# A change to a kernel

A Trainium2 kernel in Tile. Each change is traced through the code before it is run; then its result is given, and at the end why.

## The inputs

From the reference program:

~~~python
D_MODEL = 1024
BATCH = 1
SEQ = 1024
DEPTH = 1
DEC_BATCH = 1
DEC_SEQ = 1024
PAST_LEN = 128
HEAD_DIM = 64
N_DIFF_HEADS = 4
DIFF_V_DIM = 2 * HEAD_DIM
N_DIL_HEADS = 8
DIL_PATTERNS = ((128, 1), (512, 4), (2048, 16))
D_FF = 4 * D_MODEL
Q_BLOCK = 128
EPS = 1e-5
DIFF_QK_W = N_DIFF_HEADS * 2 * HEAD_DIM
DIFF_V_W = N_DIFF_HEADS * DIFF_V_DIM
DIL_W = N_DIL_HEADS * HEAD_DIM
IN_W = 2 * DIFF_QK_W + DIFF_V_W + 3 * DIL_W
MIX_W = DIFF_V_W + DIL_W
kernel_name = "hymba_diff_dilated_encoder"
_drawn_inputs = setup_inputs
def setup_inputs(seed: int = 0) -> dict:
    key = jax.random.key(seed)
    ks = jax.random.split(key, 12)
    f32 = jnp.float32
    def gain(k, shape):
        return 1.0 + 0.02 * jax.random.normal(k, shape, f32)
    return {
        "x_prompt": jax.random.normal(ks[0], (BATCH, SEQ, D_MODEL), f32),
        "x_sample": jax.random.normal(ks[1], (DEC_BATCH, DEC_SEQ, D_MODEL), f32),
        "g_mix": gain(ks[2], (DEPTH, D_MODEL)),
        "w_in": jax.random.normal(ks[3], (DEPTH, D_MODEL, IN_W), f32) * D_MODEL ** -0.5,
        "lam_qk": 0.1 * jax.random.normal(ks[4], (DEPTH, 4, HEAD_DIM), f32),
        "g_diff": gain(ks[5], (DEPTH, N_DIFF_HEADS, DIFF_V_DIM)),
        "g_dil": gain(ks[6], (DEPTH, DIL_W)),
        "w_out": jax.random.normal(ks[7], (DEPTH, MIX_W, D_MODEL), f32) * MIX_W ** -0.5,
        "g_mlp": gain(ks[8], (DEPTH, D_MODEL)),
        "w_up": jax.random.normal(ks[9], (DEPTH, D_MODEL, D_FF), f32) * D_MODEL ** -0.5,
        "w_down": jax.random.normal(ks[10], (DEPTH, D_FF, D_MODEL), f32) * D_FF ** -0.5,
        "g_final": gain(ks[11], (D_MODEL,)),
    }
def setup_inputs(seed=0):
    import zlib
    import numpy as np
    out = dict(_drawn_inputs(seed))
    spreads = {}
    factors = {'lam_qk': 27.191, 'g_diff': 21.194, 'g_dil': 16.638, 'g_mlp': 10.297, 'g_final': 7.965}
    for name, (base, spread) in spreads.items():
        noise = np.random.default_rng([zlib.crc32(name.encode()), seed]).standard_normal(out[name].shape)
        drawn = base * np.exp(spread * noise) if base else spread * noise
        out[name] = __import__('jax').numpy.asarray(drawn.astype(out[name].dtype))
    for name, factor in factors.items():
        out[name] = (out[name] * factor).astype(out[name].dtype)
    return out
~~~

## The kernel

This version passes the check below. Parts that the changes do not touch are left out, as marked.

~~~python
import math
from contextlib import ExitStack
import numpy as np
import concourse.bass as bass
import concourse.tile as tile
from concourse import mybir
from concourse.masks import make_identity
from concourse._compat import with_exitstack
F32 = mybir.dt.float32
F32R = mybir.dt.float32r
F16 = mybir.dt.float16
AF = mybir.ActivationFunctionType
ALU = mybir.AluOpType
P = 128
S = 1024
HS = 512
D = 1024
ND = D // P
NB = S // P
NH_A = 4
NH_B = 8
FF = 4096
FC = 256
NFC = FF // FC
EPS = 1e-5
PAUSE = 1.5
LAM_INIT = 0.8 - 0.6 * math.exp(0.0)
PATTERNS = ((128, 1), (512, 4), (2048, 16))
NC = 4
NA = S // NC
HB = P // 2
SW = S + 7 * P
NEG = -1.0e30
BIG = 3.0e38
G_MIX, G_MLP, G_FIN, G_DIFF, G_DIL = 0, 8, 16, 24, 28
@with_exitstack
def hymba_layer(ctx: ExitStack, tc: tile.TileContext, xT0, xT1, gains, lam_qk,
                w_in, w_out, w_up, w_down, strip_a, strip_b, perms, sels, out0, out1):
    nc = tc.nc
    PSUM = bass.MemoryType.PSUM
    DRAM = bass.MemoryType.DRAM
    xTs, outs = (xT0, xT1), (out0, out1)
    cp = ctx.enter_context(tc.tile_pool(name="const", bufs=1))
    dr = ctx.enter_context(tc.tile_pool(name="dram", bufs=1, space=DRAM))
    hp = ctx.enter_context(tc.tile_pool(name="h", bufs=32))
    big = ctx.enter_context(tc.tile_pool(name="big", bufs=8))
    qp = ctx.enter_context(tc.tile_pool(name="q", bufs=12))
    kp = ctx.enter_context(tc.tile_pool(name="k", bufs=4))
    wp = ctx.enter_context(tc.tile_pool(name="w", bufs=4))
    vp = ctx.enter_context(tc.tile_pool(name="v", bufs=3))
    sp = ctx.enter_context(tc.tile_pool(name="strip", bufs=1))
    wt = ctx.enter_context(tc.tile_pool(name="wt", bufs=5))
    lp = ctx.enter_context(tc.tile_pool(name="ln", bufs=2))
    st = ctx.enter_context(tc.tile_pool(name="stat", bufs=8))
    psS = ctx.enter_context(tc.tile_pool(name="psS", bufs=2, space=PSUM))
    psT = ctx.enter_context(tc.tile_pool(name="psT", bufs=2, space=PSUM))
    psO = ctx.enter_context(tc.tile_pool(name="psO", bufs=1, space=PSUM))
    psP = ctx.enter_context(tc.tile_pool(name="psP", bufs=1, space=PSUM))
    all_banks = [(psT, "pst"), (psP, "psp"), (psT, "pst"), (psO, "pso")]
    count = [0]
    def bank(*which):
        which = which or all_banks
        count[0] += 1
        pool, name = which[count[0] % len(which)]
        return pool.tile([P, HS], F32, name=name, tag=name)
    bT, bO, bP = (psT, "pst"), (psO, "pso"), (psP, "psp")
    ident = cp.tile([P, P], F32, name="ident")
    make_identity(nc, ident)
    ones = cp.tile([P, P], F32, name="ones")
    nc.vector.memset(ones, 1.0)
    perm_a = cp.tile([P, P], F32, name="perm_a")
    nc.sync.dma_start(out=perm_a, in_=perms[0])
    perm_b = cp.tile([P, P], F32, name="perm_b")
    nc.sync.dma_start(out=perm_b, in_=perms[1])
    sel = cp.tile([P, 2, NC], F32, name="sel")
    nc.sync.dma_start(out=sel, in_=sels)
    sel_i, sel_c = sel[:, 0], sel[:, 1]
    eps = cp.tile([P, 1], F32, name="eps")
    nc.vector.memset(eps, EPS)
    g = cp.tile([P, 32], F32, name="g")
    nc.sync.dma_start(out=g, in_=gains)
    g_diff = cp.tile([P, NH_A], F32, name="g_diff")
    nc.vector.tensor_scalar(out=g_diff, in0=g[:, G_DIFF:G_DIFF + NH_A],
                            scalar1=1.0 - LAM_INIT, scalar2=None, op0=ALU.mult)
    lq = lp.tile([P, 4, 64], F32, name="ln", tag="ln")
    nc.sync.dma_start(out=lq, in_=lam_qk.rearrange("(o a) b -> o a b", o=1).broadcast_to((P, 4, 64)))
    lpr = lp.tile([P, 2, 64], F32, name="ln", tag="ln")
    ld = cp.tile([P, 2], F32, name="ld")
# ... lines 89 to 91 left out
    le = cp.tile([P, 2], F32, name="le")
    nc.scalar.activation(out=le, in_=ld, func=AF.Exp)
    lm = cp.tile([P, 1], F32, name="lm")
    nlam = cp.tile([P, 1], F32, name="nlam")
    nc.vector.tensor_sub(out=lm, in0=le[:, 1:2], in1=le[:, 0:1])
    nc.vector.tensor_scalar(out=nlam, in0=lm, scalar1=-LAM_INIT, scalar2=None, op0=ALU.add)
    def b2f(t):
        return t.bitcast(F32)
    def split(src, hi, lo, lo_engine):
        nc.scalar.copy(out=hi, in_=src)
        lo_engine.tensor_sub(out=lo, in0=src, in1=b2f(hi))
    def load(src, where=None):
        pool, tag, bufs = where or (wp, "raw", 2)
        t = pool.tile([P, HS], F32, name=tag, tag=tag, bufs=bufs)
        nc.sync.dma_start(out=t, in_=src)
        return t
    def wsplit(src):
        raw = load(src)
        hi = wp.tile([P, HS], F32R, name="whi", tag="whi")
        lo = wp.tile([P, HS], F32R, name="wlo", tag="wlo")
        split(raw, hi, lo, nc.gpsimd)
        return hi, lo
    def rstd(sq, n):
        ps = bank(bP)
        nc.tensor.matmul(out=ps, lhsT=ones, rhs=sq, start=True, stop=True)
        r = lp.tile([P, HS], F32, name="ln", tag="ln")
        nc.scalar.activation(out=r, in_=ps, func=AF.Sqrt, bias=eps[:, 0:1], scale=1.0 / n)
        nc.vector.reciprocal(out=r, in_=r)
        return r
    def add_square(acc, t, clamp=False):
        first = acc is None
        sq = lp.tile([P, HS], F32, name="ln", tag="ln") if first else t
        nc.scalar.activation(out=sq, in_=t, func=AF.Square)
        if clamp:
            nc.vector.tensor_scalar(out=sq, in0=sq, scalar1=BIG, scalar2=None, op0=ALU.min)
        if not first:
            nc.vector.tensor_add(out=acc, in0=acc, in1=sq)
        return sq if first else acc
    def norm_split(t, gcol, r, lo_engine=nc.vector):
        nc.vector.scalar_tensor_tensor(out=t, in0=t, scalar=gcol, in1=r, op0=ALU.mult, op1=ALU.mult)
        hi = hp.tile([P, HS], F32R, name="h", tag="h")
        lo = hp.tile([P, HS], F32R, name="h", tag="h")
        split(t, hi, lo, lo_engine)
        return hi, lo
    def norm_steps(src, n, gcols, out, where=None):
        state = {"acc": None}
        def square(d):
            state["acc"] = add_square(state["acc"], load(src(d), where))
        def finish():
            state["r"] = rstd(state["acc"], n)
        def scale(d):
            out.append(norm_split(load(src(d), where), gcols[d], state["r"]))
        k = len(gcols)
        return [(0.6, lambda d=d: square(d)) for d in range(k)] + [(4.0, finish)] + \
               [(1.2, lambda d=d: scale(d)) for d in range(k)]
    def mm3(ps, terms):
        n = len(terms)
        for i, (wh, wl, xh, xl) in enumerate(terms):
            nc.tensor.matmul(out=ps, lhsT=wh, rhs=xh, start=i == 0, stop=False)
            nc.tensor.matmul(out=ps, lhsT=wh, rhs=xl, start=False, stop=False)
            nc.tensor.matmul(out=ps, lhsT=wl, rhs=xh, start=False, stop=i == n - 1)
    def halves(t, hf):
        return t[:, hf * HS:(hf + 1) * HS]
    wlist, wdone = [], []
    def weight(n):
        while len(wdone) <= min(n + 1, len(wlist) - 1):
            wdone.append([wsplit(halves(wlist[len(wdone)], i)) for i in range(2)])
        return wdone[n]
    def project_steps(x, n, hf, banks, evac):
        state = {}
        def part(d):
            if d == 0:
                state["ps"] = bank(*banks)
            w = weight(n)
            (wh, wl), (xh, xl) = w[d // 4], x[hf][d]
            e = slice(d % 4 * P, (d % 4 + 1) * P)
            for i, (l, r) in enumerate(((wh, xh), (wh, xl), (wl, xh))):
                nc.tensor.matmul(out=state["ps"], lhsT=l[:, e], rhs=r, start=d == 0 and i == 0, stop=d == ND - 1 and i == 2)
        return [(0.65, lambda d=d: part(d)) for d in range(ND)] + [(PAUSE, lambda: evac(state["ps"]))]
    yd = [dr.tile([ND, P, S], F32, name=f"yd{s}") for s in range(2)]
    rd = [dr.tile([2, P, HS], F32, name=f"rd{s}") for s in range(2)]
    od = [dr.tile([8, P, S], F32, name=f"od{s}") for s in range(2)]
    LO, HI = slice(0, 64), slice(64, 128)
    def q_steps(x, n, banks, q):
        def evac(ps):
            t4 = [qp.tile([P, HS], F32R, name="q", tag="q") for _ in range(4)]
            for m, (own, oth) in enumerate(((LO, HI), (HI, LO))):
                h, l = t4[2 * m:2 * m + 2]
                nc.scalar.activation(out=h[own], in_=ps[own], func=AF.Copy, scale=-0.125)
                nc.vector.scalar_tensor_tensor(out=l[own], in0=ps[own], scalar=-0.125,
                                               in1=b2f(h)[own], op0=ALU.mult, op1=ALU.subtract)
                nc.sync.dma_start(out=b2f(h)[oth], in_=b2f(h)[own])
                nc.sync.dma_start(out=b2f(l)[oth], in_=b2f(l)[own])
            for j in range(4):
                q[j].append(t4[j])
        return [st_ for hf in range(2) for st_ in project_steps(x, n, hf, banks, evac)]
    def k_steps(x, n, banks, k):
        def evac(ps, hf):
            if hf == 0:
                k.extend(kp.tile([P, S], F32R, name="k", tag="k") for _ in range(2))
            for m, (own, oth) in enumerate(((LO, HI), (HI, LO))):
                t = halves(k[m], hf)
                nc.scalar.copy(out=t[own], in_=ps[own])
                nc.vector.tensor_sub(out=t[oth], in0=ps[own], in1=b2f(t)[own])
        return [st_ for hf in range(2) for st_ in project_steps(x, n, hf, banks, lambda ps, hf=hf: evac(ps, hf))]
    def vT_steps(x, n, banks, vT):
        def evac(ps, hf):
            if hf == 0:
                vT.append(kp.tile([P, S], F32, name="vT", tag="k"))
            nc.scalar.copy(out=halves(vT[0], hf), in_=ps)
        return [st_ for hf in range(2) for st_ in project_steps(x, n, hf, banks, lambda ps, hf=hf: evac(ps, hf))]
    def v_steps(srcs, v, heads, banks):
        def four(b):
            ps = bank(*banks)
            n = len(srcs[b:b + 4])
            for j, src in enumerate(srcs[b:b + 4]):
                nc.tensor.transpose(out=ps[:, j * P:(j + 1) * P], in_=src(), identity=ident)
            pv = ps[:, :n * P].rearrange("p (j h e) -> p j h e", j=n, h=heads)
            vv = v[0].rearrange("p j (h c e) -> p j h c e", h=heads, c=2)[:, b:b + n]
            for h in range(heads):
                nc.scalar.copy(out=vv[:, :, h, 0, :], in_=pv[:, :, h, :])
                nc.vector.tensor_sub(out=vv[:, :, h, 1, :], in0=pv[:, :, h, :], in1=b2f(vv)[:, :, h, 0, :])
        def new():
            v.append(vp.tile([P, NB, 2 * P], F32R, name="v"))
        return [(0.0, new)] + [(0.5 + PAUSE, lambda b=b: four(b)) for b in range(0, len(srcs), 4)]
    def score(ps, p, bias, nm, l):
        nc.vector.tensor_tensor_reduce(out=p, in0=ps, in1=bias, op0=ALU.add, op1=ALU.min,
                                       scale=1.0, scalar=BIG, accum_out=nm)
        nc.scalar.activation(out=p, in_=p, func=AF.Exp, bias=nm, scale=-1.0, accum_out=l)
    def parts(ps, tag="wt", width=HS):
        hi = wt.tile([P, width], F32R, name=tag, tag=tag)
        lo = wt.tile([P, width], F32R, name=tag, tag=tag)
        nc.scalar.copy(out=hi, in_=ps)
        nc.vector.tensor_sub(out=lo, in0=ps, in1=b2f(hi))
        return hi, lo
    class Unit:
        pass
    def diff_steps(x, s, h, banks):
        u = Unit()
        u.s, u.h, u.tasks = s, h, NB // 2
        u.q, u.k, u.v, vT = [[], [], [], []], [], [], []
        n = len(wlist)
        wlist.extend([w_in[8 + h], w_in[h], w_in[4 + h]])
        def strip():
            u.strip = sp.tile([P, SW], F16, name="strip_a")
            nc.sync.dma_start(out=u.strip, in_=strip_a[h])
        steps = vT_steps(x, n, banks, vT)
# ... lines 239 to 241 left out
    def diff_a(u, n):
        u.w = getattr(u, "w", {})
        todo = []
        for b in range(2):
            i = 2 * n + b
            pm = []
            nm = st.tile([P, 2], F32, name="nm")
            l = st.tile([P, 2], F32, name="l")
            for m in range(2):
                yield 0.45 * b + 0.12 * m
                ps = psS.tile([P, S], F32, name="pss")
# ... lines 253 to 257 left out
                p = big.tile([P, S], F32, name="big", tag="big")
# ... lines 259 to 262 left out
            r = st.tile([P, 2], F32, name="r")
            nc.vector.reciprocal(out=r, in_=l)
            c1 = st.tile([P, 1], F32, name="c1")
# ... lines 266 to 272 left out
    def diff_b(u, n):
        ws = [u.w.pop(2 * n), u.w.pop(2 * n + 1)]
        po, v = [], u.v[0]
        def pv(kb, hi, lo):
            if kb == 0:
                po.append(bank(bO))
            reg = po[0][:, :256]
            for j in range(2):
                h, l = (t[:, 256 * j:256 * (j + 1)] for t in (hi, lo))
                first, last = kb + j == 0, kb + j == NB - 1
                nc.tensor.matmul(out=reg, lhsT=v[:, kb + j, :P], rhs=h, start=first, stop=False)
                nc.tensor.matmul(out=reg, lhsT=v[:, kb + j, :P], rhs=l, start=False, stop=False)
                nc.tensor.matmul(out=reg, lhsT=v[:, kb + j, P:], rhs=h, start=False, stop=last)
# ... lines 286 to 300 left out
        o = wt.tile([P, HS], F32, name="wt", tag="wt")
        nc.scalar.copy(out=o[:, :256], in_=po[0][:, :256])
        nc.sync.dma_start(out=od[u.s][u.h][:, 256 * n:256 * (n + 1)], in_=o[:, :256])
    def dil_steps(x, s, pr, banks):
        u = Unit()
        u.s, u.pr, u.tasks = s, pr, 2
# ... lines 307 to 309 left out
        def strip():
            u.bias = sp.tile([P, 2, 640], F32, name="strip_b")
            nc.sync.dma_start(out=u.bias, in_=strip_b[:, 2 * pr:2 * pr + 2])
        steps = vT_steps(x, n, banks, vT)
        steps += v_steps([lambda j=j: vT[0][:, P * j - HB:P * j + HB] for j in range(1, NB)], u.v1, 2, banks)
        def ends():
            ps = bank(*banks)
            vv = u.v1[0][:, NB - 1].rearrange("p (h c e) -> p h c e", h=2, c=2)
            for j, (rows, cols) in enumerate(((LO, slice(0, P)), (HI, slice(S - P, S)))):
                nc.tensor.transpose(out=ps[:, j * P:(j + 1) * P], in_=vT[0][:, cols], identity=ident)
                pv = ps[rows, j * P:(j + 1) * P].rearrange("p (h e) -> p h e", h=2)
                nc.scalar.copy(out=vv[rows, :, 0], in_=pv)
                nc.vector.tensor_sub(out=vv[rows, :, 1], in0=pv, in1=b2f(vv)[rows, :, 0])
# ... lines 323 to 327 left out
    def dil_a(u, m):
        k = u.k[m]
        kc = big.tile([P, S], F32R, name="kc", tag="big")
        nc.scalar.copy(out=kc.rearrange("p (c a) -> p a c", c=NC), in_=b2f(k).rearrange("p (a c) -> p a c", c=NC))
        b1, b2 = u.bias[:, m, :256], u.bias[:, m, 256:]
        s1 = st.tile([P, 2, NB], F32, name="s1", bufs=3)
        s2 = st.tile([P, 2, NB], F32, name="s2", bufs=3)
        p1, p2 = [], []
        for hf in range(2):
            ps = psS.tile([P, S], F32, name="pss")
            pt = big.tile([P, S], F32, name="big", tag="big")
# ... lines 339 to 350 left out
        for cf in range(2):
            ps = psS.tile([P, S], F32, name="pss")
            pt = big.tile([P, S], F32, name="big", tag="big")
# ... lines 354 to 365 left out
        def spread(src, nv, mask):
            e = st.tile([P, nv, 2, 4, 4], F32, name=f"e{nv}", bufs=1)
            for v in range(nv):
                nc.vector.tensor_tensor(out=e[:, v], in0=src[v], in1=mask, op=ALU.mult)
            return e
        def cross(e, nv, lhsT, mask):
            ps = bank(bO)[:, :nv * 32]
            nc.tensor.matmul(out=ps, lhsT=lhsT, rhs=e.rearrange("p v h i c -> p (v h i c)"), start=True, stop=True)
            f = st.tile([P, nv, 2, 4, 4], F32, name=f"g{nv}", bufs=1)
            pv = ps.rearrange("p (v h i c) -> p v h i c", v=nv, h=2, i=4)
            for v in range(nv):
                nc.vector.tensor_tensor(out=f[:, v], in0=pv[:, v], in1=mask, op=ALU.mult)
            return f
# ... lines 379 to 385 left out
        uu = st.tile([P, 2, NB], F32, name="uu", bufs=2)
        nc.vector.reduce_sum(out=uu, in_=f.rearrange("p v h i c -> p v (h i) c"), axis=mybir.AxisListType.X)
        nM = st.tile([P, NB], F32, name="nM", bufs=2)
        dd = st.tile([P, 2, NB], F32, name="dd", bufs=2)
# ... lines 390 to 393 left out
        L = st.tile([P, 2, NB], F32, name="L", bufs=2)
# ... lines 395 to 397 left out
        nc.vector.reciprocal(out=L[:, 0], in_=L[:, 0])
# ... lines 399 to 407 left out
        f2 = st.tile([P, NC, 2], F32, name="f2", bufs=2)
# ... lines 409 to 415 left out
    def dil_b(u, m):
        p1, p2 = u.p1.pop(m), u.p2.pop(m)
        v1, v2 = u.v1[0], u.v2[0]
        def chunk(i, c):
            if i == 0:
                return p1[i][:, HB:HB + P] if c else p1[i][:, :HB]
            return p1[i][:, P * c:min(P * (c + 1), p1[i].shape[1])]
        vs = slice(m * P, (m + 1) * P)
        o = psS.tile([P, S], F32, name="pss")
        first = [True, True]
        def pv1(va, wa, b0, b1, last):
            bank = b0 // 4
            nc.tensor.matmul(out=o[:, b0 * P:b1 * P], lhsT=va, rhs=wa, start=first[bank], stop=last,
                             skip_group_check=True)
            first[bank] = False
        def band(j, hi, lo):
# ... lines 432 to 440 left out
            if j == 7:
                for n, w in enumerate((hi, lo)):
                    pv1(v1[LO, 7, vs], w[LO, 2 * P:3 * P], 0, 1, n == 1)
                    pv1(v1[HI, 7, vs], w[HI, 3 * P:], 7, 8, n == 1)
        ready = None
        for j in (1, 3, 5, 7):
            yield 0.02 + 0.05 * j
            ps = bank(bT)
            def tr(n, cols):
                nc.tensor.transpose(out=ps[:cols.shape[1], n * P:(n + 1) * P], in_=cols, identity=ident)
            tr(0, chunk(j - 1, 1)), tr(1, chunk(j, 0))
            if j < 7:
                tr(2, chunk(j, 1)), tr(3, chunk(j + 1, 0))
            else:
                tr(2, chunk(0, 0)), tr(3, p1[7][:, HB:HB + P])
            n = 4 if j < 7 else 2
            hi = wt.tile([P, HS], F32R, name="wt", tag="wt")
            lo = wt.tile([P, HS], F32R, name="wt", tag="wt")
# ... lines 459 to 471 left out
        x = big.tile([P, S], F32, name="big", tag="big")
        for hf in range(2):
            nc.scalar.copy(out=halves(x, hf), in_=halves(o, hf))
        o2 = psS.tile([P, S], F32, name="pss")
        def classes(c, hi, lo):
            reg = o2[:, NA * c:NA * (c + 1)]
            for kc in range(2):
                va = v2[:, 2 * c + kc, vs]
                ws = slice(kc * 256, (kc + 1) * 256)
                nc.tensor.matmul(out=reg, lhsT=va, rhs=hi[:, ws], start=kc == 0, stop=False)
                nc.tensor.matmul(out=reg, lhsT=va, rhs=lo[:, ws], start=False, stop=kc == 1)
        ready = None
        for c in range(NC):
            yield 0.5 + 0.1 * c
            ps = bank(bT)
            for kc in range(2):
                for h2 in range(2):
                    n = 2 * kc + h2
                    nc.tensor.transpose(out=ps[:, n * P:(n + 1) * P], in_=p2[2 * c + h2][:, kc * P:(kc + 1) * P],
                                        identity=ident)
            t = parts(ps)
# ... lines 493 to 499 left out
        for hf in range(2):
            xc = x.rearrange("p (a c) -> p c a", c=NC)[:, 2 * hf:2 * hf + 2]
            nc.vector.tensor_add(out=xc, in0=halves(o2, hf).rearrange("p (c a) -> p c a", c=2), in1=xc)
        for hf in range(2):
            z = wt.tile([P, HS], F32, name="wt", tag="wt")
            nc.scalar.copy(out=z[LO], in_=halves(x, hf)[HI])
            nc.vector.tensor_add(out=halves(x, hf)[LO], in0=halves(x, hf)[LO], in1=z[LO])
        nc.sync.dma_start(out=od[u.s][4 + u.pr, 64 * m:64 * m + 64], in_=x[LO])
    def osrc(s, i, hf):
        return halves(od[s][i], hf)
    def mix_steps(s, hf, out, where=None):
        def head(h):
            t = load(osrc(s, h, hf), where)
            r = rstd(add_square(None, t, clamp=True), P)
            out.append(norm_split(t, g_diff[:, h:h + 1], r))
        return [(4.0, lambda h=h: head(h)) for h in range(NH_A)] + \
            norm_steps(lambda d: osrc(s, 4 + d, hf), 512, [g[:, G_DIL + d:G_DIL + d + 1] for d in range(4)], out, where)
    def out_steps(s, mix, hf, banks):
        state = {"acc": None}
        def evac(ps, dm):
            t = load(halves(xTs[s][dm * P:(dm + 1) * P], hf), (wt, "wt", 5))
            nc.vector.tensor_add(out=t, in0=ps, in1=t)
            nc.sync.dma_start(out=halves(yd[s][dm], hf), in_=t)
            if dm == 0:
                state["acc"] = lp.tile([P, HS], F32, name="ln", tag="ln")
                nc.scalar.activation(out=state["acc"], in_=t, func=AF.Square)
            else:
                sq = wt.tile([P, HS], F32, name="wt", tag="wt")
                nc.scalar.activation(out=sq, in_=t, func=AF.Square)
                nc.gpsimd.tensor_add(out=state["acc"], in0=state["acc"], in1=sq)
        def finish():
            r = rstd(state["acc"], D)
            nc.sync.dma_start(out=rd[s][hf], in_=r)
        n = len(wlist)
        wlist.extend(w_out[dm] for dm in range(ND))
        steps = []
        for dm in range(ND):
            steps += project_steps(mix, n + dm, hf, banks, lambda ps, dm=dm: evac(ps, dm))
        return steps + [(1.5, finish)]
    def gain(g0):
        return [g[:, g0 + d:g0 + d + 1] for d in range(ND)]
    def mlp_norm_steps(s, hf, out, where):
        state = {}
        def start():
            state["r"] = lp.tile([P, HS], F32, name="ln", tag="ln")
            nc.sync.dma_start(out=state["r"], in_=rd[s][hf])
        def scale(d):
            t = load(halves(yd[s][d], hf), where)
            out.append(norm_split(t, gain(G_MLP)[d], state["r"], nc.gpsimd if d % 2 else nc.vector))
        return [(0.0, start)] + [(1.0, lambda d=d: scale(d)) for d in range(ND)]
    def mlp_steps(s, x, yt):
        def new_y():
            for d in range(ND):
                t = big.tile([P, S], F32, name="big", tag="big")
                nc.sync.dma_start(out=t, in_=yd[s][d])
                yt.append(t)
        def chunk_steps(c):
            a = [[None, None], [None, None]]
            w, wd = [], []
            def weights():
                w.extend([[wsplit(halves(w_up[2 * c + j], i)) for i in range(2)] for j in range(2)])
            def up(hf, j):
                ps = bank()
                for d in range(ND):
                    (wh, wl), (xh, xl) = w[j][d // 4], x[hf][d]
                    e = slice(d % 4 * P, (d % 4 + 1) * P)
                    for i, (l, r) in enumerate(((wh, xh), (wh, xl), (wl, xh))):
                        nc.tensor.matmul(out=ps, lhsT=l[:, e], rhs=r, start=d + i == 0, stop=d == ND - 1 and i == 2)
                t = wt.tile([P, HS], F32, name="wt", tag="wt")
                nc.scalar.activation(out=t, in_=ps, func=AF.Relu)
                nc.vector.tensor_mul(out=t, in0=t, in1=t)
                ah = qp.tile([P, HS], F32R, name="q", tag="q")
                al = kp.tile([P, HS], F32R, name="k", tag="k")
                split(t, ah, al, nc.vector)
                a[hf][j] = (ah, al)
            def weights_down():
                rows = [slice((2 * c + j) * P, (2 * c + j + 1) * P) for j in range(2)]
                wd.extend([[wsplit(w_down[rows[j], hd * HS:(hd + 1) * HS]) for j in range(2)] for hd in range(2)])
            def down(hf, d):
                ps = bank()
                e = slice(d % 4 * P, (d % 4 + 1) * P)
                mm3(ps, [(wd[d // 4][j][0][:, e], wd[d // 4][j][1][:, e], *a[hf][j]) for j in range(2)])
                nc.vector.tensor_add(out=halves(yt[d], hf), in0=ps, in1=halves(yt[d], hf))
            order = [(hf, j) for hf in range(2) for j in range(2)]
            steps = [(0.0, weights)] + [(5.2, lambda o=o: up(*o)) for o in order]
            if c == 0:
                steps.append((0.0, new_y))
            steps.append((0.0, weights_down))
            return steps + [(1.3, lambda hf=hf, d=d: down(hf, d)) for hf in range(2) for d in range(ND)]
        return [chunk_steps(c) for c in range(NFC)]
    def final_steps(s, hf, yt):
        state = {}
        def square(d):
            t = halves(yt[d], hf)
            if d == 0:
                state["acc"] = lp.tile([P, HS], F32, name="ln", tag="ln")
                nc.scalar.activation(out=state["acc"], in_=t, func=AF.Square)
            else:
                sq = wt.tile([P, HS], F32, name="wt", tag="wt")
                nc.scalar.activation(out=sq, in_=t, func=AF.Square)
                nc.vector.tensor_add(out=state["acc"], in0=state["acc"], in1=sq)
        def finish():
            state["r"] = rstd(state["acc"], D)
        def scale(d):
            t = halves(yt[d], hf)
            nc.vector.scalar_tensor_tensor(out=t, in0=t, scalar=gain(G_FIN)[d], in1=state["r"], op0=ALU.mult, op1=ALU.mult)
            nc.sync.dma_start(out=halves(outs[s][d * P:(d + 1) * P], hf), in_=t)
        return [(0.5, lambda d=d: square(d)) for d in range(ND)] + [(3.0, finish)] + \
               [(0.6, lambda d=d: scale(d)) for d in range(ND)]
    def run(steps):
        for _, f in steps:
            f()
    def timed(steps):
        total = sum(c for c, _ in steps) or 1.0
        t = 0.0
        for c, f in steps:
            yield t / total
            f()
            t += c
    def together(*streams):
        heap = []
        for i, g_ in enumerate(streams):
            t = next(g_, None)
            if t is not None:
                heap.append((t, i, g_))
        while heap:
            heap.sort(key=lambda e: e[:2])
            _, i, g_ = heap.pop(0)
            t = next(g_, None)
            if t is not None:
                heap.append((t, i, g_))
    def cut(steps, n):
        total, out, t = sum(c for c, _ in steps), [[] for _ in range(n)], 0.0
        for c, f in steps:
            out[min(int(n * t / (total + 1e-9)), n - 1)].append((c, f))
            t += c
        return out
    def unit_steps(x, s, i, banks):
        return (diff_steps if i % 2 else dil_steps)(x, s, i // 2, banks)
    def stage_a(u, n):
        return (dil_a if u.tasks == 2 else diff_a)(u, n)
    def stage_b(u, n):
        return (dil_b if u.tasks == 2 else diff_b)(u, n)
    def norm_x(s, where=None):
        x = [[], []]
        steps = []
        for hf in range(2):
            steps += norm_steps(lambda d, hf=hf: halves(xTs[s][d * P:(d + 1) * P], hf), D, gain(G_MIX), x[hf], where)
        return x, steps
    in_big = (big, "big", 8)
    x, steps = norm_x(0, in_big)
    run(steps)
    u, steps = unit_steps(x, 0, 0, all_banks)
    run(steps)
    before = None
    for n in range(16):
        if n == 7:
            x, extra = norm_x(1)
            nxt, steps = unit_steps(x, 1, 0, [bP])
            steps = extra + steps
        elif n == 15:
            mixes = [[], []]
            steps = []
            for hf in range(2):
                steps += mix_steps(0, hf, mixes[hf])
            steps += out_steps(0, mixes, 0, [bP])
            nxt = None
        else:
            nxt, steps = unit_steps(x, (n + 1) // 8, (n + 1) % 8, [bP])
        for k, f in enumerate(cut(steps, u.tasks)):
            together(*([before] if before else []), stage_a(u, k), timed(f))
            before = stage_b(u, k)
        u = nxt
    together(before, timed(out_steps(0, mixes, 1, [bP])))
    mix1 = [[], []]
    for hf in range(2):
        run(mix_steps(1, hf, mix1[hf], in_big))
    for hf in range(2):
        run(out_steps(1, mix1, hf, all_banks))
    xs = [[], []]
    for hf in range(2):
        run(mlp_norm_steps(0, hf, xs[hf], in_big))
    y0, y1 = [], []
    m0 = mlp_steps(0, xs, y0)
    for c in range(NFC):
        run(m0[c])
    xs1 = [[], []]
    for hf in range(2):
        run(mlp_norm_steps(1, hf, xs1[hf], None))
    m1 = mlp_steps(1, xs1, y1)
    for hf in range(2):
        run(final_steps(0, hf, y0))
    for c in range(NFC):
        run(m1[c])
    for hf in range(2):
        run(final_steps(1, hf, y1))
def _biases():
    p = np.arange(P)[:, None]
    a = np.abs(p - (np.arange(SW)[None, :] - 7 * P))
    a = np.stack([2.0 ** (-8.0 * (h + 1) / NH_A) * a for h in range(NH_A)])
    def count(dist):
        n = np.zeros(dist.shape, np.int64)
        for window, dil in PATTERNS:
            n += (dist % dil == 0) & (dist <= dil * (window // (2 * dil)))
        return n
    d1 = np.abs(p - (np.arange(2 * P)[None, :] - HB))
    n1 = np.where(d1 <= HB, count(d1), 0)
    d2 = NC * np.abs(p - (np.arange(NA + P)[None, :] - P))
    n2 = np.where(d2 > HB, count(d2), 0)
    d, n = np.concatenate([d1, d2], axis=1), np.concatenate([n1, n2], axis=1)
    b = [np.where(n > 0, 2.0 ** (-8.0 * (h + 1) / NH_B) * d - np.log(np.maximum(n, 1)), -NEG) for h in range(NH_B)]
    return a.astype(np.float16), np.ascontiguousarray(np.stack(b, axis=1).astype(np.float32))
def _selections():
    p = np.arange(P)
    same = (p[:, None] % 32 == p[None, :] // NC).astype(np.float32)
    n = np.arange(4)[None, :]
    sel = np.stack([p[:, None] // 32 == n, p[:, None] % NC == n], axis=1).astype(np.float32)
    return np.stack([same, np.ascontiguousarray(same.T)]), np.ascontiguousarray(sel)
def kernel(**inputs):
# ... lines 719 to 721 left out
    c = np.ascontiguousarray
    cols = lambda v: v.reshape(-1, P).T
    tiles = lambda w: c(w.reshape(ND, P, -1, P).transpose(2, 1, 0, 3)).reshape(-1, P, ND * P)
    bias_a, bias_b = _biases()
    perms, sels = _selections()
    arrays = {
        "xT0": c(a["x_prompt"][0].T),
        "xT1": c(a["x_sample"][0].T),
        "gains": c(np.concatenate([cols(a["g_mix"][0]), cols(a["g_mlp"][0]), cols(a["g_final"]),
                                   cols(a["g_diff"][0]), cols(a["g_dil"][0])], axis=1)),
        "lam_qk": c(a["lam_qk"][0]),
        "w_in": tiles(a["w_in"][0]),
# ... lines 734 to 740 left out
    }
    nc = _bacc.Bacc("TRN2", target_bir_lowering=False, num_devices=1)
    args = []
    for name, arr in arrays.items():
        args.append(nc.dram_tensor(name, arr.shape, mybir.dt.from_np(arr.dtype), kind="ExternalInput").ap())
    for i in range(2):
        args.append(nc.dram_tensor(f"out_{i}_dram", (D, S), F32, kind="ExternalOutput").ap())
    with tile.TileContext(nc) as tc:
        hymba_layer(tc, *args)
    r = _run(nc, [arrays], core_ids=[0])
    return tuple(c(r.results[0][f"out_{i}_dram"].T)[None] for i in range(2))
~~~

## The check

Each version is built for the chip and then run in the instruction-level simulator with its race detector on. The run must end, and the outputs must be finite and agree with the reference within bounds. A version can fail by a data race, a semaphore race, a deadlock, NaN or inf, wrong values, a read of memory that it has not written, or a refusal by the build. The simulator fills memory that was never written with NaN and refuses most reads of bytes that still belong to an earlier tile. Tile gives a tile its slot at its first write; tiles of one tag take their slots in the order in which the code first writes them, while other ready work may be reordered; a deadlock over slots is found when the kernel is built.

## Change 1, to the kernel above

~~~diff
--- before.py
+++ after.py
@@ -111,39 +111,29 @@
         lo = wp.tile([P, HS], F32R, name="wlo", tag="wlo")
         split(raw, hi, lo, nc.gpsimd)
         return hi, lo
-    def rstd(sq, n):
-        ps = bank(bP)
-        nc.tensor.matmul(out=ps, lhsT=ones, rhs=sq, start=True, stop=True)
-        r = lp.tile([P, HS], F32, name="ln", tag="ln")
-        nc.scalar.activation(out=r, in_=ps, func=AF.Sqrt, bias=eps[:, 0:1], scale=1.0 / n)
-        nc.vector.reciprocal(out=r, in_=r)
-        return r
-    def add_square(acc, t, clamp=False):
-        first = acc is None
-        sq = lp.tile([P, HS], F32, name="ln", tag="ln") if first else t
+    def rstd(acc, n, banks=None):
+        ps = bank(*(banks or [bP]))
+        nc.tensor.matmul(out=ps, lhsT=ones, rhs=acc, start=True, stop=True)
+        nc.scalar.activation(out=acc, in_=ps, func=AF.Sqrt, bias=eps[:, 0:1], scale=1.0 / n)
+        nc.vector.reciprocal(out=acc, in_=acc)
+        return acc
+    def add_square(acc, t, sq, engine=nc.gpsimd):
         nc.scalar.activation(out=sq, in_=t, func=AF.Square)
-        if clamp:
-            nc.vector.tensor_scalar(out=sq, in0=sq, scalar1=BIG, scalar2=None, op0=ALU.min)
-        if not first:
-            nc.vector.tensor_add(out=acc, in0=acc, in1=sq)
-        return sq if first else acc
-    def norm_split(t, gcol, r, lo_engine=nc.vector):
-        nc.vector.scalar_tensor_tensor(out=t, in0=t, scalar=gcol, in1=r, op0=ALU.mult, op1=ALU.mult)
+        if acc is None:
+            return sq
+        engine.tensor_add(out=acc, in0=acc, in1=sq)
+        return acc
+    def new_ln():
+        return lp.tile([P, HS], F32, name="ln", tag="ln")
+    def new_wt():
+        return wt.tile([P, HS], F32, name="wt", tag="wt")
+    def split_h(t, lo_engine=nc.gpsimd):
         hi = hp.tile([P, HS], F32R, name="h", tag="h")
         lo = hp.tile([P, HS], F32R, name="h", tag="h")
         split(t, hi, lo, lo_engine)
         return hi, lo
-    def norm_steps(src, n, gcols, out, where=None):
-        state = {"acc": None}
-        def square(d):
-            state["acc"] = add_square(state["acc"], load(src(d), where))
-        def finish():
-            state["r"] = rstd(state["acc"], n)
-        def scale(d):
-            out.append(norm_split(load(src(d), where), gcols[d], state["r"]))
-        k = len(gcols)
-        return [(0.6, lambda d=d: square(d)) for d in range(k)] + [(4.0, finish)] + \
-               [(1.2, lambda d=d: scale(d)) for d in range(k)]
+    def scaled(t, gcol, r, out=None):
+        nc.vector.scalar_tensor_tensor(out=t if out is None else out, in0=t, scalar=gcol, in1=r, op0=ALU.mult, op1=ALU.mult)
     def mm3(ps, terms):
         n = len(terms)
         for i, (wh, wl, xh, xl) in enumerate(terms):
@@ -505,15 +495,56 @@
             nc.scalar.copy(out=z[LO], in_=halves(x, hf)[HI])
             nc.vector.tensor_add(out=halves(x, hf)[LO], in0=halves(x, hf)[LO], in1=z[LO])
         nc.sync.dma_start(out=od[u.s][4 + u.pr, 64 * m:64 * m + 64], in_=x[LO])
+    def x_stat_steps(s, hf, r):
+        def square(d):
+            t = load(halves(xTs[s][d * P:(d + 1) * P], hf))
+            if d == 0:
+                r.append(new_ln())
+            add_square(None if d == 0 else r[0], t, r[0] if d == 0 else t)
+        return [(1.0, lambda d=d: square(d)) for d in range(ND)] + [(3.0, lambda: rstd(r[0], D))]
+    def x_split_steps(s, hf, r, out):
+        def scale(d):
+            t = load(halves(xTs[s][d * P:(d + 1) * P], hf))
+            scaled(t, gain(G_MIX)[d], r[0])
+            out.append(split_h(t))
+        return [(1.2, lambda d=d: scale(d)) for d in range(ND)]
     def osrc(s, i, hf):
         return halves(od[s][i], hf)
+    def head_norm_steps(s, h):
+        def one(hf):
+            t = load(osrc(s, h, hf))
+            acc = new_ln()
+            nc.scalar.activation(out=acc, in_=t, func=AF.Square)
+            nc.gpsimd.tensor_scalar(out=acc, in0=acc, scalar1=BIG, scalar2=1.0, op0=ALU.min, op1=ALU.mult)
+            state[hf] = t, rstd(acc, P)
+        def two(hf):
+            t, r = state[hf]
+            scaled(t, g_diff[:, h:h + 1], r)
+            nc.sync.dma_start(out=osrc(s, h, hf), in_=t)
+        state = {}
+        return [st_ for hf in range(2) for st_ in ((2.0, lambda hf=hf: one(hf)), (2.0, lambda hf=hf: two(hf)))]
+    def dil_norm_steps(s):
+        steps = []
+        for hf in range(2):
+            state = {"acc": None}
+            def square(d, hf=hf, state=state):
+                t = load(osrc(s, NH_A + d, hf))
+                if d == 0:
+                    state["acc"] = new_ln()
+                add_square(None if d == 0 else state["acc"], t, state["acc"] if d == 0 else t)
+            def finish(state=state):
+                rstd(state["acc"], NH_B * 64)
+            def scale(d, hf=hf, state=state):
+                t = load(osrc(s, NH_A + d, hf))
+                scaled(t, g[:, G_DIL + d:G_DIL + d + 1], state["acc"])
+                nc.sync.dma_start(out=osrc(s, NH_A + d, hf), in_=t)
+            steps += [(0.7, lambda d=d, f=square: f(d)) for d in range(4)] + [(2.0, finish)] + \
+                     [(0.7, lambda d=d, f=scale: f(d)) for d in range(4)]
+        return steps
     def mix_steps(s, hf, out, where=None):
-        def head(h):
-            t = load(osrc(s, h, hf), where)
-            r = rstd(add_square(None, t, clamp=True), P)
-            out.append(norm_split(t, g_diff[:, h:h + 1], r))
-        return [(4.0, lambda h=h: head(h)) for h in range(NH_A)] + \
-            norm_steps(lambda d: osrc(s, 4 + d, hf), 512, [g[:, G_DIL + d:G_DIL + d + 1] for d in range(4)], out, where)
+        def one(i):
+            out.append(split_h(load(osrc(s, i, hf), where), nc.vector if i % 2 else nc.gpsimd))
+        return [(0.8, lambda i=i: one(i)) for i in range(8)]
     def out_steps(s, mix, hf, banks):
         state = {"acc": None}
         def evac(ps, dm):
@@ -521,15 +552,10 @@
             nc.vector.tensor_add(out=t, in0=ps, in1=t)
             nc.sync.dma_start(out=halves(yd[s][dm], hf), in_=t)
             if dm == 0:
-                state["acc"] = lp.tile([P, HS], F32, name="ln", tag="ln")
-                nc.scalar.activation(out=state["acc"], in_=t, func=AF.Square)
-            else:
-                sq = wt.tile([P, HS], F32, name="wt", tag="wt")
-                nc.scalar.activation(out=sq, in_=t, func=AF.Square)
-                nc.gpsimd.tensor_add(out=state["acc"], in0=state["acc"], in1=sq)
+                state["acc"] = new_ln()
+            add_square(None if dm == 0 else state["acc"], t, state["acc"] if dm == 0 else new_wt())
         def finish():
-            r = rstd(state["acc"], D)
-            nc.sync.dma_start(out=rd[s][hf], in_=r)
+            nc.sync.dma_start(out=rd[s][hf], in_=rstd(state["acc"], D, banks))
         n = len(wlist)
         wlist.extend(w_out[dm] for dm in range(ND))
         steps = []
@@ -541,11 +567,12 @@
     def mlp_norm_steps(s, hf, out, where):
         state = {}
         def start():
-            state["r"] = lp.tile([P, HS], F32, name="ln", tag="ln")
+            state["r"] = new_ln()
             nc.sync.dma_start(out=state["r"], in_=rd[s][hf])
         def scale(d):
             t = load(halves(yd[s][d], hf), where)
-            out.append(norm_split(t, gain(G_MLP)[d], state["r"], nc.gpsimd if d % 2 else nc.vector))
+            scaled(t, gain(G_MLP)[d], state["r"])
+            out.append(split_h(t, nc.gpsimd if d % 2 else nc.vector))
         return [(0.0, start)] + [(1.0, lambda d=d: scale(d)) for d in range(ND)]
     def mlp_steps(s, x, yt):
         def new_y():
@@ -565,7 +592,7 @@
                     e = slice(d % 4 * P, (d % 4 + 1) * P)
                     for i, (l, r) in enumerate(((wh, xh), (wh, xl), (wl, xh))):
                         nc.tensor.matmul(out=ps, lhsT=l[:, e], rhs=r, start=d + i == 0, stop=d == ND - 1 and i == 2)
-                t = wt.tile([P, HS], F32, name="wt", tag="wt")
+                t = new_wt()
                 nc.scalar.activation(out=t, in_=ps, func=AF.Relu)
                 nc.vector.tensor_mul(out=t, in0=t, in1=t)
                 ah = qp.tile([P, HS], F32R, name="q", tag="q")
@@ -592,20 +619,17 @@
         def square(d):
             t = halves(yt[d], hf)
             if d == 0:
-                state["acc"] = lp.tile([P, HS], F32, name="ln", tag="ln")
-                nc.scalar.activation(out=state["acc"], in_=t, func=AF.Square)
-            else:
-                sq = wt.tile([P, HS], F32, name="wt", tag="wt")
-                nc.scalar.activation(out=sq, in_=t, func=AF.Square)
-                nc.vector.tensor_add(out=state["acc"], in0=state["acc"], in1=sq)
+                state["acc"] = new_ln()
+            add_square(None if d == 0 else state["acc"], t, state["acc"] if d == 0 else new_wt(),
+                       nc.gpsimd if d % 2 else nc.vector)
         def finish():
-            state["r"] = rstd(state["acc"], D)
+            rstd(state["acc"], D, all_banks)
         def scale(d):
             t = halves(yt[d], hf)
-            nc.vector.scalar_tensor_tensor(out=t, in0=t, scalar=gain(G_FIN)[d], in1=state["r"], op0=ALU.mult, op1=ALU.mult)
+            scaled(t, gain(G_FIN)[d], state["acc"])
             nc.sync.dma_start(out=halves(outs[s][d * P:(d + 1) * P], hf), in_=t)
-        return [(0.5, lambda d=d: square(d)) for d in range(ND)] + [(3.0, finish)] + \
-               [(0.6, lambda d=d: scale(d)) for d in range(ND)]
+        return [(0.5, lambda d=d: square(d)) for d in range(ND)], \
+            [(3.0, finish)] + [(0.6, lambda d=d: scale(d)) for d in range(ND)]
     def run(steps):
         for _, f in steps:
             f()
@@ -640,59 +664,87 @@
         return (dil_a if u.tasks == 2 else diff_a)(u, n)
     def stage_b(u, n):
         return (dil_b if u.tasks == 2 else diff_b)(u, n)
-    def norm_x(s, where=None):
-        x = [[], []]
-        steps = []
+    x = [[], []]
+    xt, r0 = [], [[], []]
+    for d in range(ND):
+        t = big.tile([P, S], F32, name="big", tag="big")
         for hf in range(2):
-            steps += norm_steps(lambda d, hf=hf: halves(xTs[s][d * P:(d + 1) * P], hf), D, gain(G_MIX), x[hf], where)
-        return x, steps
-    in_big = (big, "big", 8)
-    x, steps = norm_x(0, in_big)
-    run(steps)
+            nc.sync.dma_start(out=halves(t, hf), in_=halves(xTs[0][d * P:(d + 1) * P], hf))
+        xt.append(t)
+    def x0_stat_steps(hf):
+        def square(d):
+            t = halves(xt[d], hf)
+            if d == 0:
+                r0[hf].append(new_ln())
+            add_square(None if d == 0 else r0[hf][0], t, r0[hf][0] if d == 0 else new_wt(),
+                       nc.gpsimd if d % 2 else nc.vector)
+        return [(0.6, lambda d=d: square(d)) for d in range(ND)] + [(3.0, lambda: rstd(r0[hf][0], D, all_banks))]
+    def x0_split_steps(hf):
+        def scale(d):
+            t = halves(xt[d], hf)
+            scaled(t, gain(G_MIX)[d], r0[hf][0])
+            x[hf].append(split_h(t, nc.gpsimd if d % 2 else nc.vector))
+        return [(0.6, lambda d=d: scale(d)) for d in range(ND)]
     u, steps = unit_steps(x, 0, 0, all_banks)
+    weight(0)
+    run(x0_stat_steps(0))
+    run(x0_split_steps(0))
+    run(x0_stat_steps(1))
+    run(x0_split_steps(1))
     run(steps)
     before = None
+    r1, mix0 = [[], []], [[], []]
     for n in range(16):
+        s, i = n // 8, n % 8
+        front = []
+        if n == 5 or n == 6:
+            front += x_stat_steps(1, n - 5, r1[n - 5])
+        if i >= 3 and i % 2:
+            front += head_norm_steps(s, i // 2 - 1)
+        if n == 9:
+            front += head_norm_steps(0, 3)
+        if n == 10:
+            front += dil_norm_steps(0)
         if n == 7:
-            x, extra = norm_x(1)
+            x = [[], []]
             nxt, steps = unit_steps(x, 1, 0, [bP])
-            steps = extra + steps
+            for hf in range(2):
+                front += x_split_steps(1, hf, r1[hf], x[hf])
         elif n == 15:
-            mixes = [[], []]
-            steps = []
+            nxt, steps = None, []
             for hf in range(2):
-                steps += mix_steps(0, hf, mixes[hf])
-            steps += out_steps(0, mixes, 0, [bP])
-            nxt = None
+                steps += mix_steps(0, hf, mix0[hf])
+            steps += out_steps(0, mix0, 0, [bP])
         else:
             nxt, steps = unit_steps(x, (n + 1) // 8, (n + 1) % 8, [bP])
-        for k, f in enumerate(cut(steps, u.tasks)):
+        for k, f in enumerate(cut(front + steps, u.tasks)):
             together(*([before] if before else []), stage_a(u, k), timed(f))
             before = stage_b(u, k)
         u = nxt
-    together(before, timed(out_steps(0, mixes, 1, [bP])))
-    mix1 = [[], []]
+    together(before, timed(dil_norm_steps(1) + out_steps(0, mix0, 1, [bP])))
+    run(head_norm_steps(1, 3))
+    mix1, x, y = [[], []], [[[], []], [[], []]], [[], []]
     for hf in range(2):
-        run(mix_steps(1, hf, mix1[hf], in_big))
-    for hf in range(2):
-        run(out_steps(1, mix1, hf, all_banks))
-    xs = [[], []]
-    for hf in range(2):
-        run(mlp_norm_steps(0, hf, xs[hf], in_big))
-    y0, y1 = [], []
-    m0 = mlp_steps(0, xs, y0)
-    for c in range(NFC):
-        run(m0[c])
-    xs1 = [[], []]
-    for hf in range(2):
-        run(mlp_norm_steps(1, hf, xs1[hf], None))
-    m1 = mlp_steps(1, xs1, y1)
-    for hf in range(2):
-        run(final_steps(0, hf, y0))
-    for c in range(NFC):
-        run(m1[c])
-    for hf in range(2):
-        run(final_steps(1, hf, y1))
+        run(mix_steps(1, hf, mix1[hf], (big, "big", 8)))
+    run(out_steps(1, mix1, 0, all_banks))
+    together(timed(out_steps(1, mix1, 1, all_banks)), timed(mlp_norm_steps(0, 0, x[0][0], (big, "big", 8))))
+    run(mlp_norm_steps(0, 1, x[0][1], (big, "big", 8)))
+    m = [mlp_steps(s, x[s], y[s]) for s in range(2)]
+    fin = [[final_steps(s, hf, y[s]) for hf in range(2)] for s in range(2)]
+    for c in range(NFC - 1):
+        run(m[0][c])
+    last = m[0][NFC - 1]
+    run(last[:-16])
+    together(timed(last[-16:]), timed(mlp_norm_steps(1, 0, x[1][0], None) + mlp_norm_steps(1, 1, x[1][1], None)))
+    first = m[1][0]
+    together(timed(first[:5]), timed([st_ for hf in range(2) for part in fin[0][hf] for st_ in part]))
+    run(first[5:])
+    for c in range(1, NFC - 1):
+        run(m[1][c])
+    last = m[1][NFC - 1]
+    run(last[:-8])
+    together(timed(last[-8:]), timed(fin[1][0][0] + fin[1][0][1]))
+    run(fin[1][1][0] + fin[1][1][1])
 def _biases():
     p = np.arange(P)[:, None]
     a = np.abs(p - (np.arange(SW)[None, :] - 7 * P))
~~~

### Trace

1. The hunks, in order.
 - `rstd` now writes its result into `acc` (tag "ln") and may take other banks. `add_square` takes a destination and an engine. `new_ln`, `new_wt`, `split_h` and `scaled` replace `norm_split` and `norm_steps`.
 - New: `x_stat_steps`, `x_split_steps` (tags "raw", "ln", "h"), `head_norm_steps`, `dil_norm_steps` ("raw", "ln", rows of `od` rewritten in DRAM). `mix_steps` only loads and splits.
 - `out_steps`, `mlp_norm_steps`, `up` and `final_steps` use the new helpers. `final_steps` returns two lists.
 - Main body: `xt` in 8 "big" tiles, `x0_stat_steps`, `x0_split_steps`, `weight(0)` called early. A `front` list goes before each unit's steps. `r1` holds the statistics of stream 1. The tail interleaves stages by `together`.
 - Pool declarations are untouched: "ln" keeps `bufs=2`, "raw" keeps 2, "h" 32, "big" 8, "wt" 5.

2. `rstd`: `matmul(out=ps, lhsT=ones, rhs=acc ...)`, then `activation(out=acc, in_=ps, func=AF.Sqrt ...)`, then reciprocal in place. Does the overwrite of `acc` meet the matmul's read? The activation reads `ps`, which the matmul produced, and Tile tracks the write after read on `acc`. ScalarE reads PSUM and writes SBUF, which is legal. The statistics now live in the same "ln" tile as the sum, so one tile per norm instead of two.

3. New GpSimd operands: `engine.tensor_add(out=acc, in0=acc, in1=sq)` has `acc` and `sq` in SBUF at every call ("ln", "raw" or "wt"). The clamp `nc.gpsimd.tensor_scalar(out=acc, in0=acc, scalar1=BIG, scalar2=1.0, op0=ALU.min, op1=ALU.mult)` is SBUF to SBUF as well. The Trainium skill's page "PSUM — Partial Sum Buffer" forbids only PSUM operands to GpSimd, and none occurs. An infinite square becomes 3e38, as before, and the factor 1.0 leaves it.

4. Startup. `xt` takes 8 "big" tiles, all 8 slots. `kc` and `pt` of the first stage come after the last reader of `xt`, which is `x0_split_steps(1)`. `weight(0)` makes weights 0 and 1, i.e. 4 `whi` and 4 `wlo`, filling 4 slots of each. `unit_steps` captured `x` while empty, but `x_split` appends to the same lists before `run(steps)` indexes `x[hf][d]`. `r0[0]` and `r0[1]` are two "ln" tiles. `r0[0]` is last read before `r0[1]` is first written. No problem here, beyond the two setup tiles `lq` and `lpr` of the same tag, whose printed use ends in the lambda block.

5. The h tag at the change of stream. `x = [[], []]` at n == 7 leaves the old lists to units 0 to 7. Unit 7's projections run in the loop trip n = 6, so the 32 old tiles are past their last read before the 32 new ones are written at n = 7. Closed by `unit_steps(x, (n + 1) // 8, (n + 1) % 8, [bP])` at n = 6.

6. "ln" tiles through the loop, two slots.
 - n = 3: i = 3, `head_norm_steps(0, 0)`. `one(0)` takes an "ln" tile, `two(0)` reads it last; `one(1)` and `two(1)` likewise. One live at a time.
 - n = 5: `x_stat_steps(1, 0, r1[0])` puts `new_ln()` in `r1[0]`; call it A. Its last reader is `scaled(t, gain(G_MIX)[d], r[0])` in `x_split_steps(1, 0, ...)`, which runs at n = 7. Then `head_norm_steps(0, 1)`: two tiles in succession in the other slot. Fits.
 - n = 6: `x_stat_steps(1, 1, r1[1])` puts `new_ln()` in `r1[1]`; call it B. i = 6 is even, so no head norm. A and B now occupy both slots.
 - n = 7: which comes first in `front`?

7. At n = 7, `if i >= 3 and i % 2:` is met with i = 7, so `front += head_norm_steps(s, i // 2 - 1)` adds `head_norm_steps(0, 2)`. Only afterwards does the `n == 7` branch add `front += x_split_steps(1, hf, r1[hf], x[hf])`. So code order is one(0), two(0), one(1), two(1), then the 8 scales reading A, then the 8 reading B. `acc = new_ln()` in `one(0)` is a third "ln" tile, C, whose first write `nc.scalar.activation(out=acc, in_=t, func=AF.Square)` needs A or B released. A is released only after scale(7) of half 0.

8. Could the scheduler run the scales ahead of C, as other ready work? The scales do not depend on C by data. But each does `t = load(...)`, tag "raw" with bufs 2. In that tag `one(0)` loads R1 and `one(1)` loads R2, both written before the scales' R3. R1's last reader is in `two(0)`: `scaled(t, g_diff[:, h:h + 1], r)` and the store after it, where `r` is C. R2 waits likewise for the "ln" tile D of `one(1)`.
 The DMA writes of R1 and R2 need nothing from "ln", so they can take their slots, but neither is ever released without C and D. R3 needs one of them. Tiles of one tag are first written in code order, so R3 cannot pass R1 or R2.

9. The cycle: C waits for A (or B); A waits for scale(0..7) of half 0; scale(0) waits for R3; R3 waits for R1 or R2; R1 waits for C, and R2 for D, which follows C. B waits for half 1's scales, whose loads are later still than R3. `wsplit` loads may lie between these in code order, but they only add raw tiles that cannot relieve R1 and R2; a weight tile between R1 and R2 passes through and frees its slot to R2. The cycle does not depend on timing or on the cut into tasks, because `cut(front + steps, ...)` keeps the order of steps within one stream. Lines of `dil_b`, `diff_a` and the like that are left out cannot release A or B, whose readers are in the printed `x_split_steps`.

10. Was the old form free of this? There `norm_x(1)` ran wholly inside n == 7, and no head norm stood between a statistic and its use. The hold across trips n = 5 to 7 is new.

11. Remaining places. n = 9: head 3 of stream 0 comes after unit 7's last `diff_b`, which ran at n = 8. n = 10: `dil_norm_steps(0)` with one "ln" tile; rows 4 to 7 of `od[0]` are complete. `dil_norm_steps(1)` in the first `together` of the tail touches only rows from units 8, 10, 12, 14, finished by then, and `before` is a diff unit. `out_steps(1, mix1, 1)` beside `mlp_norm_steps(0, 0)` holds two "ln" tiles, which fits. DRAM rewriting in place is ordered by tile dependencies: load, scale, store.

12. Operand legality and reads before writes showed nothing. The slot cycle of steps 7 to 9 holds on every schedule and would be met while slots are allocated, before any simulated instruction. The forecast is a deadlock over the "ln" and "raw" tags at n = 7, found by the build.

Verdict before the run: it deadlocks (chance of passing: 4 in 100).

### Result

The version deadlocked.

~~~text
DeadlockException: Deadlock detected!
Tile raw_5756 (needed by I-5757, InstDMACopy from kernel.py::106) is waiting for a slot of tag 'raw' (without tag= or offset=, a tile's tag is its name) of pool 'w' (bufs=2); all of that tag's slots are held by raw_5671, raw_5708.
Tile ln_5673 (needed by I-5674, InstActivation from kernel.py::517) is waiting for a slot of tag 'ln' (without tag= or offset=, a tile's tag is its name) of pool 'ln' (bufs=2); all of that tag's slots are held by ln_4124, ln_4960.
Tile strip_b_8048 (needed by I-8049, InstDMACopy from kernel.py::302) is waiting for a slot of tag 'strip_b' (without tag= or offset=, a tile's tag is its name) of pool 'strip' (bufs=1); all of that tag's slots are held by strip_b_6571.
Tile strip_a_8796 (needed by I-8797, InstDMACopy from kernel.py::227) is waiting for a slot of tag 'strip_a' (without tag= or offset=, a tile's tag is its name) of pool 'strip' (bufs=1); all of that tag's slots are held by strip_a_7247.
If the tiles on a line above must be live at the same time, raise bufs= for their tag or give some of them another tag.
  line 800, in kernel: with tile.TileContext(nc) as tc:
~~~

## Trying a fix

Steps 7 to 9 found it: `ln_5673` is the tile C of `one(0)`, `ln_4124` and `ln_4960` are A and B, and `raw_5671`, `raw_5708` are R1 and R2 ahead of `raw_5756`. The scales must precede the head norm. The strip lines are later units queued behind.

~~~diff
--- before.py
+++ after.py
@@ -709,6 +709,5 @@
             x = [[], []]
             nxt, steps = unit_steps(x, 1, 0, [bP])
-            for hf in range(2):
-                front += x_split_steps(1, hf, r1[hf], x[hf])
+            front = x_split_steps(1, 0, r1[0], x[0]) + x_split_steps(1, 1, r1[1], x[1]) + front
         elif n == 15:
             nxt, steps = None, []
~~~

All 16 scales now load, read A or B and free their "raw" slots before `one(0)` asks for a third "ln" tile, so the cycle is open. The 32 "h" slots are free after unit 7's projections, and no buffer is added. At the other printed places at most two "ln" tiles are live. The risk left is a fault later in the loop or tail, or in a left-out line, that the build never reached. Chance of passing: 85 in 100.

The patched version passed the check.

The run confirms that the cycle is gone and that nothing behind it fails the check; the patched version was not run on a chip. The patch cures the fault for the check and keeps the whole change, giving up only the head norm's earlier place in the trip at n = 7. "The scales must precede the head norm" is too strong: a third "ln" slot would also open the cycle, if space allows.

## Why change 1 failed

The deciding rule stands with the check: tiles of one tag are first written in the order in which the code writes them. The split loads therefore cannot overtake the head loads, although no data ties them together. Before the change `norm_x(1)` made and used each statistic within the trip n = 7, with no head norm between.

On a chip. The build stops while the instructions are being ordered, so no program exists and nothing reaches a chip.

The trace in hindsight. The forecast was right, and by the real cause. Steps 7 to 9 decided it, and they hold in the slots and the order that they name. The message confirms both full tags and both waits.

Step 9 is false where "`wsplit` loads may lie between these in code order": `cut(front + steps, ...)` puts every step of `front` before the projections that call `weight`, so none lies between the head and split loads. The cycle does not need them.

Step 11 is loose in "`dil_norm_steps(0)` with one "ln" tile": the loop over `hf` leads to two calls of `new_ln()`, with one tile live at a time.

The result bears out the answer of step 8, that the scales cannot run ahead. The patched version shows that the order inside `front` was enough to decide between a deadlock and a pass, with `bufs=2` unchanged.

To carry over. When a tile is kept while other steps take tiles of its tag, as here from one loop trip to a later one, count the live tiles of that tag against `bufs` at every point between. Then check whether steps placed before its last reader need the same tag while holding slots of any tag that this reader, or the work that it depends on, still has to take.
